# A change to a kernel

A Trainium2 kernel in raw Bass. Each change is traced through the code before it is run; then its result is given, and at the end why.

## The inputs

From the reference program:

~~~python
D_MODEL = 2048
BATCH = 1
SEQ = 256
DEPTH = 1
CONV_CH = 1024
CONV_K = 31
N_HEADS = 8
QK_NOPE = 128
QK_ROPE = 64
V_HEAD = 128
QK_HEAD = QK_NOPE + QK_ROPE
Q_LORA = 768
KV_LORA = 512
ATTN_CH = N_HEADS * V_HEAD
MIX_WIDTH = CONV_CH + ATTN_CH
IN_COLS = 2 * CONV_CH + Q_LORA + KV_LORA + QK_ROPE
ROPE_THETA = 10000.0
Q_BLOCK = 128
D_FF = ((8 * D_MODEL // 3 + 255) // 256) * 256
EPS = 1e-6
MIX_WIDTH_2 = D_MODEL
HEAD_DIM = 128
ATTN_WIDTH = MIX_WIDTH_2 // 2
ATTN_HEADS = ATTN_WIDTH // HEAD_DIM
KV_HEADS = 2
GQA_GROUP = ATTN_HEADS // KV_HEADS
WINDOW = 128
ATTN_BLOCK = 128
GLA_WIDTH = MIX_WIDTH_2 - ATTN_WIDTH
GLA_HEADS = 4
GLA_KEY_WIDTH = GLA_WIDTH // 2
GLA_DK = GLA_KEY_WIDTH // GLA_HEADS
GLA_DV = GLA_WIDTH // GLA_HEADS
GLA_DECAY_RANK = 16
GLA_GATE_NORMALIZER = 16.0
GLA_CHUNK = 64
D_FF_2 = 5632
CONV_WIDTH = 3
NORM_EPS = 1e-6
IN_TOTAL = sum(IN_WIDTHS)
_drawn_inputs = setup_inputs
def setup_inputs(seed=0):
    out = dict(first_inputs(seed))
    for name, value in second_inputs(seed + 1).items():
        if name != "x":
            out[name + "_2"] = value
    return out
def setup_inputs(seed=0):
    import zlib
    import numpy as np
    out = dict(_drawn_inputs(seed))
    spreads = {}
    factors = {'conv_ln_b': 3.958,
     'norm1_g_2': 5.277,
     'attn_q_norm_g_2': 8.0,
     'attn_k_norm_g_2': 8.0,
     'attn_sink_2': 8.0,
     'gla_ba_fwd_2': 7.547,
     'gla_ba_bwd_2': 7.451,
     'gla_out_norm_g_2': 8.0,
     'norm2_g_2': 5.915,
     'conv_b_2': 6.333}
    for name, (base, spread) in spreads.items():
        noise = np.random.default_rng([zlib.crc32(name.encode()), seed]).standard_normal(out[name].shape)
        drawn = base * np.exp(spread * noise) if base else spread * noise
        out[name] = __import__('jax').numpy.asarray(drawn.astype(out[name].dtype))
    for name, factor in factors.items():
        out[name] = (out[name] * factor).astype(out[name].dtype)
    return out
~~~

## The kernel

This version passes the check below. Parts that the changes do not touch are left out, as marked.

~~~python
from contextlib import ExitStack
import numpy as np
import concourse.bass as bass
from concourse import mybir
F32 = mybir.dt.float32
F32R = mybir.dt.float32r
I32 = mybir.dt.int32
ALU = mybir.AluOpType
ACT = mybir.ActivationFunctionType
X = mybir.AxisListType.X
P = 128
SEQ = 256
# ... lines 13 to 20 left out
CC = CONV // P
# ... lines 22 to 36 left out
THETA = 10000.0
HD = 128
KVH = 2
GH, DK, DV, RANK, CHUNK = 4, 128, 256, 16, 64
NCH = SEQ // CHUNK
Z2 = 4640
W2 = Z2 // 10
QA, KA, VA, QG, KG, VG, GG, LR = 0, 1024, 1280, 1536, 2048, 2560, 3584, 4608
B2_ORDER = [9, 3, 4, 5, 6, 7, 2, 1, 8, 0]
NORM_WARM = 16, 12
START_WARM = 8, 10
GLA0, GLA_STEP = 51, 5
MIX_FILL = 78
HEAD_ORDER = [4, 5, 6, 7, 0, 1, 2, 3]
PAIR_ORDER = [2, 3, 0, 1]
OUT2_TILES = ([(2, i) for i in range(3)] + [(3, i) for i in range(3)] + [(2, 3), (3, 3)]
              + [(0, i) for i in range(4)] + [(1, i) for i in range(4)])
XT4_ORDER = [4, 5, 6, 7, 0, 1, 2, 3]
SHAPES = []
def _phase(blocks, tiles, width):
    start = len(SHAPES)
    SHAPES.extend([(kc, width(b)) for b in range(blocks) for kc in tiles])
    return start
LATW = Z1 // 3
T_IN1 = _phase(GATES + 3, [2] * 8, lambda b: NB if b < GATES else LATW)
T_UQ = _phase(3, [2] * 3, lambda b: NB)
T_UKV = _phase(4, [2] * 2, lambda b: NB)
T_OUT1 = _phase(8, [2] * 4, lambda b: NB)
OUT1_TILES = ([(n, i) for i in range(4) for n in range(2)] + [(n, i) for n in range(2, 4) for i in range(4)]
              + [(n, i) for n in range(4) for i in range(4)])
SLOTS = 14
SLOT_TILE0 = T_UKV + 2
SLOT_TAPS = [2, 5, 6, 6] + [8] * 7 + [5, 4, 4]
ATT_END = [7, 8, 12, 16]
LN_MEAN, LN_VAR, LN_SPREAD, MIX_VAR = 10, 12, 13, 21
T_FF1 = _phase(2 * FB, [2] * 8, lambda b: NB)
DN_TILES = [2] * 20 + [1] * 4
T_DN1 = _phase(4, DN_TILES, lambda b: NB)
T_IN2 = _phase(10, [2] * 8, lambda b: W2)
T_OUT2 = _phase(8, [2] * 4, lambda b: NB)
T_FF2 = _phase(2 * FB, [2] * 8, lambda b: NB)
# ... lines 78 to 86 stand in the diff
    return T_DN2 + 2 * DN2_PAIRS * g + (2 * b + p if p < 2 else 2 * p + b)
def dn2_order(g):
    return [(0, 0), (1, 0), (0, 1), (1, 1)] + [(p, b) for p in range(2, DN2_PAIRS) for b in range(2)]
G_FF1 = 9
G_IN2 = G_FF1 + FB
G_FF2 = G_IN2 + 5
F_XT1, F_LAT, F_MIX1, F_XT2, F_FF1 = 0, 8, 13, 21, 29
F_XT3 = F_FF1
F_MIX2, F_XT4 = F_XT3 + 8, F_XT3 + 16
def tp_bank(F):
    return 4 + (F + (2 if F >= F_XT3 else 0)) % 4
GAINS = [("pre_mix_norm", KD), ("q_norm", QC), ("kv_norm", KVC), ("conv_b", CC), ("conv_ln_g", CC),
         ("conv_ln_b", CC), ("conv_out_norm", CC), ("attn_out_norm", CC), ("pre_ffn_norm", KD),
         ("norm1_g_2", KD), ("norm2_g_2", KD)]
G_AT, _n = {}, 0
for _name, _k in GAINS:
    G_AT[_name] = _n
    _n += _k
G_ROWS = _n
SMALL = len(GAINS) - 1 + 9
def build(nc, a, out):
    ctx = ExitStack()
    with ctx:
        def sb(name, shape, dt=F32):
            return ctx.enter_context(nc.sbuf_tensor(name, shape, dt))
        def overlay(tensors):
            inner = ExitStack()
            got = [inner.enter_context(nc.sbuf_tensor(n, s, d)) for n, s, d in tensors]
            inner.close()
            return got
        def sem(name):
            return ctx.enter_context(nc.semaphore(name))
        amax = sb("amax", [P, 2, 2, 4])
        asum = sb("asum", [P, 2, 2, 2])
        sinkb = sb("sinkb", [P, HEADS])
        ss = sb("ss", [P, 64])
        x_sb = sb("x_sb", [P, TOK, DM])
        raw = sb("raw", [P, RING, 2, NB])
        w_hi = sb("w_hi", [P, RING, 2, NB], F32R)
        w_lo = sb("w_lo", [P, RING, 2, NB], F32R)
        ident = sb("ident", [P, P])
# ... lines 128 to 198 left out
        hi_ready, lo_ready, tile_used = sem("hi_ready"), sem("lo_ready"), sem("tile_used")
# ... lines 200 to 207 left out
        dve_step, act_step, pool_step = sem("dve_step"), sem("act_step"), sem("pool_step")
# ... lines 209 to 222 left out
        row_sq, row_y, x_new = sem("row_sq"), sem("row_y"), sem("x_new")
# ... lines 224 to 227 left out
        comb_ready, comb_hi, comb_split, comb_used = sem("comb_ready"), sem("comb_hi"), sem("comb_split"), sem("comb_used")
        sums_ready, sums_hi, sums_split = sem("sums_ready"), sem("sums_hi"), sem("sums_split")
        first_copied, extra_free = sem("first_copied"), sem("extra_free")
# ... lines 231 to 242 left out
        def dn2_extra(g, n):
            return ps[:, 4 * (1 - g) + n, :]
# ... lines 245 to 396 left out
        def _(pool):
            count = [0]
            def step(ins):
                count[0] += 1
                ins.then_inc(pool_step, 1)
                pool.wait_ge(pool_step, count[0])
# ... lines 403 to 422 left out
            def rotate(part):
                _, h0, n, _, _ = QK_PARTS[part]
# ... lines 425 to 431 left out
                pool.wait_ge(qk_normed, part + 1)
# ... lines 433 to 437 left out
                pool.tensor_tensor(x2, r4, r1, ALU.add).then_inc(rope_ready, 1)
                pool.wait_ge(rope_ready, part + 2)
# ... lines 440 to 451 left out
        def _(pe):
# ... lines 453 to 939 left out
            for g in range(32):
# ... lines 941 to 949 left out
                elif 0 <= (g - 4) // 2 < HEADS:
# ... lines 951 to 999 left out
            def dn2_seven(g, p):
                n, k = seven_count(g, p), SUM_PAIRS.index(p)
                first, last = p == SEVEN[g][0], p == SEVEN[g][-1]
                ca, cb = dn2_tile(g, p, 0), dn2_tile(g, p, 1)
                pe.wait_ge(lo_ready, ca + 1)
                three(dn2_extra(g, 0), a_half(p, 0, 0), in_ring(ca, 0), first, last)
# ... lines 1006 to 1010 left out
                three(dn2_extra(g, 3), a_sum(k, 0), combined(0), first, last)
                three(dn2_extra(g, 2), a_sum(k, 1), combined(1), first, last).then_inc(comb_used, 1)
                pe.wait_ge(comb_split, 2 * n + 2)
                three(dn2_extra(g, 1), a_sum(k, 2), combined(2), first, last)
                three(dn2_bank(g, 1, 0), a_half(p, 1, 1), combined(3), False, False).then_inc(comb_used, 1)
# ... lines 1016 to 1028 left out
            for g in range(2):
                for p, b in dn2_order(g):
# ... lines 1031 to 1034 left out
                    if g == 1 and (p, b) == (0, 0):
                        pe.wait_ge(extra_free, 1)
                    if g == 1 and (p, b) == (SEVEN[1][0], 0):
# ... lines 1038 to 1040 left out
                    if p not in SEVEN[g]:
                        dn2_plain(g, p, b)
                    elif b == 0:
# ... lines 1044 to 1046 left out
        def _(act):
            done = [0]
# ... lines 1049 to 1055 left out
            def hi_upto(n):
                for g in range(done[0], n):
                    split_hi(g, 0)
                done[0] = max(done[0], n)
# ... lines 1060 to 1063 left out
            def step(ins):
                count[0] += 1
                ins.then_inc(act_step, 1)
                act.wait_ge(act_step, count[0])
# ... lines 1068 to 1273 left out
            def y_squares(n, ts=range(TOK)):
# ... lines 1275 to 1281 left out
                elif len(ts) == 1:
# ... lines 1283 to 1339 left out
            done[0] = T_DN1
# ... lines 1341 to 1349 left out
            done[0] = T_IN2
# ... lines 1351 to 1418 left out
            def part_squares(part):
                name, h0, n, p, _ = QK_PARTS[part]
                in_sbuf(act, p, G_IN2)
                in_sbuf(act, p - 1, G_IN2)
                if part >= 2:
                    act.wait_ge(sq_done, 7)
                base = (0, 4, 0, 4)[part]
# ... lines 1426 to 1439 left out
                    ins = act.activation(gb_flat[:, 3584 + t * DV:3584 + (t + 1) * DV],
                                         z2[:, t, QG + h * DV:QG + (h + 1) * DV], ACT.Square,
                                         accum_out=r_of(ss, "gla", t * GH + h, 1))
                    if h < GH - 1:
                        step(ins)
                if h == GH - 1:
                    ins.then_inc(sq_done, 1)
            def split_copy(F, pair_at, bank, after=None):
                act.wait_ge(tp_ready, F + 1)
                if after is not None:
                    act.wait_ge(tile_used, after)
                act.activation(hT_hi[:, 2 * pair_at:2 * pair_at + 2, :], ps[:, bank, :].rearrange("p (c s) -> p c s", c=2),
                               ACT.Copy).then_inc(tp_hi, 1)
            for g in range(43, 80):
                h, k = gla_slot(g - 2)
                if g % 8 == 3 and g > 43:
                    z2_block(g // 8 - 1)
                if k == 0 and 1 <= h <= GH:
                    gla_squares(h - 1)
                if k == 1 and 0 <= h < GH:
                    k_copy(h)
                if g == 60:
                    part_squares(0)
                if g == 68:
                    part_squares(1)
                if g == 76:
                    act.wait_ge(kpe_ready, 4)
                    act.activation(kaT[:].rearrange("p g s -> p (g s)"), ps[:, 6, :], ACT.Copy).then_inc(kpe_ready, 1)
                    for p in (0, 5, 8):
                        in_sbuf(act, p, G_IN2)
                    act.activation(z2[:, :, GG:GG + 2 * NB], z2[:, :, GG:GG + 2 * NB], ACT.Silu).then_inc(gate2_ready, 1)
                hi_upto(T_IN2 + g + 2)
            for g in range(32):
                if 0 <= g - 2 - (MIX_FILL - 80) < 4:
                    n = g - 2 - (MIX_FILL - 80)
                    split_copy(F_MIX2 + n, 4 + n, tp_bank(F_MIX2 + n), T_IN2 + 77 + n)
                if g == 3:
                    z2_block(9)
                if g % 4 == 2 and g // 4 < 4:
                    p = g // 4
                    act.wait_ge(at_T, HEADS + p + 1)
# ... lines 1481 to 1487 stand in the diff
                    i = (g - 5) // 2
                    if 0 <= i < HEADS:
                        act.wait_ge(at_PT, HEADS + i + 1)
                        if i >= 2:
                            act.wait_ge(at_PV, HEADS + i - 1)
                        act.activation(att2_p[:, i % 2].rearrange("p k s -> p (k s)"), ps[:, 6, :], ACT.Copy).then_inc(at_pT, 1)
                    if g % 4 == 1 and 0 <= (g - 9) // 4 < 4:
                        p = (g - 9) // 4
                        split_copy(F_MIX2 + 4 + p, PAIR_ORDER[p], 4)
                    i = (g - 3) // 2
                    if 0 <= i < HEADS:
                        e, h = i % 2, HEAD_ORDER[i]
                        act.wait_ge(at_max, HEADS + i + 1)
                        if i >= 2:
                            act.wait_ge(at_PT, HEADS + i - 1)
                        for t in range(TOK):
                            act.activation(amax[:, e, t, 3:4], sinkb[:, h:h + 1], ACT.Exp, bias=amax[:, e, t, 2:3])
                        for t in range(TOK):
                            ins = act.activation(att2_s[:, e, t, :], ps[:, 5, t * SEQ:(t + 1) * SEQ], ACT.Exp,
                                                 bias=amax[:, e, t, 2:3], scale=float(HD) ** -0.5,
                                                 accum_out=asum[:, e, 0, t:t + 1])
                        ins.then_inc(at_exp, 1)
                i = (g - 6) // 2
                if g % 2 == 0 and 0 <= i < HEADS:
                    e, h = i % 2, HEAD_ORDER[i]
                    act.wait_ge(at_PV, HEADS + i + 1)
                    act.wait_ge(at_sum, HEADS + i + 1)
                    for t in range(TOK):
                        ins = act.activation(z2[:, t, h * HD:(h + 1) * HD],
                                             ps[:, 7, e * SEQ + t * HD:e * SEQ + (t + 1) * HD], ACT.Copy,
                                             scale=asum[:, e, 1, t:t + 1])
                    ins.then_inc(at_out, 1)
                if g >= 29:
                    fill_hi(F_XT4 + g - 29, hT_hi, 2 * XT4_ORDER[g - 29], ("norm2_g_2", 2 * XT4_ORDER[g - 29]))
                hi_upto(min(T_OUT2 + g + 2, T_FF2))
            for n in range(3, 8):
                if n >= 4:
                    act.wait_ge(tile_used, T_FF2)
                fill_hi(F_XT4 + n, hT_hi, 2 * XT4_ORDER[n], ("norm2_g_2", 2 * XT4_ORDER[n]))
                hi_upto(T_FF2 + n + 1)
# ... lines 1528 to 1556 left out
                hi_tiles(T_FF2, 16 * j, 2, 3)
                copy2(j - 1, 1)
                hi_tiles(T_FF2, 16 * j, 3, 6)
                silu2(j - 1)
                hi_tiles(T_FF2, 16 * j, 6, 8)
                center2(j - 1, 1)
                hi_tiles(T_FF2, 16 * j, 8, 11)
                copy2(j, 0)
                hidden_hi(j - 1)
                hi_tiles(T_FF2, 16 * j, 11, 16)
            done[0] = T_DN2
            hi_upto(T_DN2 + 2)
            center2(FB - 1, 0)
            hi_upto(T_DN2 + 3)
            copy2(FB - 1, 1)
            hi_upto(T_DN2 + 6)
            silu2(FB - 1)
            hi_upto(T_DN2 + 8)
            center2(FB - 1, 1, val_end)
            hi_upto(T_DN2 + 11)
            hidden_hi(FB - 1)
            hi_upto(T_DN2 + 12)
            def second_chunk_hi(c):
                s = c % RING
                act.wait_ge(raw_landed[s], landed(c, 0))
                act.wait_ge(tile_used, c - RING + 1)
                act.activation(w_hi[:, s, 1, :], raw[:, s, 1, :], ACT.Copy).then_inc(hi_ready, 1)
            def sums_round(k):
                act.wait_ge(sums_ready, k + 1)
                hi = s_hi0 if k < 4 else s_hi1
                act.activation(hi[:, k % 4], a_sums[:], ACT.Copy).then_inc(sums_hi, 1)
            def comb_round(n):
                for i in range(2):
                    act.wait_ge(comb_ready, 2 * n + i + 1)
                    act.activation(w_comb_hi[:, 2 * i:2 * i + 2, :], w_comb[:, 2 * i:2 * i + 2, :], ACT.Copy).then_inc(comb_hi, 1)
            for g in range(2):
                for p, b in dn2_order(g):
                    c = dn2_tile(g, p, b)
                    if c < T_DN2 + 12:
                        continue
                    if b == 1 and p in SEVEN[g]:
# ... lines 1598 to 1609 stand in the diff
            done = [0]
            count = [0]
            def split_lo(c0, step):
                kc, width = SHAPES[c0]
                s = c0 % RING
                dve.wait_ge(hi_ready, c0 + 1 + step)
                dve.tensor_tensor(w_lo[:, s, :kc, :width], raw[:, s, :kc, :width],
                                  w_hi[:, s, :kc, :width].bitcast(F32), ALU.subtract).then_inc(lo_ready, 1)
            def lo_upto(n):
                for g in range(done[0], n):
                    split_lo(g, 0)
                done[0] = max(done[0], n)
            def lo_tiles(c0, step, lo, hi):
                for g in range(c0 + lo, c0 + hi):
                    split_lo(g, step)
            def step(ins):
                count[0] += 1
                ins.then_inc(dve_step, 1)
                dve.wait_ge(dve_step, count[0])
            def fill_lo(F, hi, lo, k, gain=None, apart=0):
                b = tp_bank(F)
                for i in range(2):
                    if apart and i == 0:
                        dve.wait_ge(first_hi, apart)
                    else:
                        dve.wait_ge(tp_hi, F + 1)
                    if apart and i:
                        b = tp_bank(F + 2)
                    src = ps[:, b, i * SEQ:(i + 1) * SEQ]
                    h = hi[:, k + i, :].bitcast(F32)
                    if gain:
                        at = G_AT[gain[0]] + gain[1] + i
                        ins = dve.scalar_tensor_tensor(out=lo[:, k + i, :], in0=src, scalar=gains[:, at:at + 1],
                                                       in1=h, op0=ALU.mult, op1=ALU.subtract)
                    else:
                        ins = dve.tensor_tensor(lo[:, k + i, :], src, h, ALU.subtract)
                    if apart and i == 0:
                        ins.then_inc(first_chunk, 1)
                ins.then_inc(tp_free, 1)
            def mean_sq(name, width, src=None):
                dve.tensor_scalar(r_of(ms, name), r_of(ss, name) if src is None else src, 1.0 / width, EPS, ALU.mult,
                                  ALU.add).then_inc(ms_ready, 1)
# ... lines 1652 to 1690 left out
            step(dve.tensor_scalar(tt[1], tt[1], ROUND, None, ALU.add))
            step(dve.tensor_scalar(tt[1], tt[1], -ROUND, None, ALU.add))
            lo_upto(14)
            for c in (C1, C2, C3):
                step(dve.scalar_tensor_tensor(out=tt[0], in0=tt[1], scalar=-c, in1=tt[0], op0=ALU.mult, op1=ALU.add))
            dve.tensor_scalar(tt[0], tt[0], PI_IN, -PI_IN, ALU.min, ALU.max).then_inc(trig_arg, 1)
            tap = [0]
            def taps(n):
                for _ in range(n):
# ... lines 1700 to 1710 left out
                    dve.scalar_tensor_tensor(out=cv[:, c, :], in0=uT[:, c, j:j + SEQ],
                                             scalar=convw[:, j * CC + c:j * CC + c + 1], in1=cv[:, c, :],
                                             op0=ALU.mult, op1=ALU.add).then_inc(conv_tap, 1)
                    tap[0] += 1
            for g in range(16, 56):
# ... lines 1716 to 1718 left out
                if g == 23:
                    dve.wait_ge(trig_abs, 1)
                    dve.tensor_scalar(tt[2], tt[1], -1.0, float(np.pi / 2), ALU.mult, ALU.add).then_inc(trig_arg, 1)
# ... lines 1722 to 1730 left out
            dve.tensor_scalar(ms[:, at:at + 2], ss[:, at:at + 2], 1.0 / QL, EPS, ALU.mult, ALU.add)
            dve.tensor_scalar(ms[:, at + 2:at + 4], ss[:, at + 2:at + 4], 1.0 / KVL, EPS, ALU.mult,
                              ALU.add).then_inc(ms_ready, 1)
# ... lines 1734 to 1736 left out
            def rope(dst, src, half, heads, at, tmp):
# ... lines 1738 to 1745 left out
                return dve.tensor_tensor(dst[:, :, :, half:2 * half], dst[:, :, :, half:2 * half], t1, ALU.add)
# ... lines 1747 to 1770 left out
            def attn1_max(h):
# ... lines 1772 to 1775 left out
                step(dve.tensor_tensor(att1_s[:, e, :], ps[:, 5, 0:3 * P], mask1[:], ALU.add))
# ... lines 1777 to 1802 left out
            def chunk_sum(src):
                step(dve.tensor_tensor(lnsq[:, 0:4, :], src[:, 0:4, :], src[:, 4:8, :], ALU.add))
                step(dve.tensor_tensor(lnsq[:, 0:2, :], lnsq[:, 0:2, :], lnsq[:, 2:4, :], ALU.add))
                dve.tensor_tensor(lnsq[:, 0, :], lnsq[:, 0, :], lnsq[:, 1, :], ALU.add).then_inc(ln_dve, 1)
# ... lines 1807 to 1811 left out
            sums = ps[:, 4, 0:SEQ].unsqueeze(1).to_broadcast([P, CC // 2, SEQ])
            for f in range(2):
                half = cv[:, CC // 2 * f:CC // 2 * (f + 1), :]
                dve.scalar_tensor_tensor(out=half, in0=sums, scalar=-1.0 / CONV, in1=half, op0=ALU.mult,
                                         op1=ALU.add).then_inc(ln_centre, 1)
            lo_upto(T_OUT1 + 13)
            for f in range(2):
                c = CC // 2 * f
                dve.wait_ge(ln_square, f + 1)
                step(dve.tensor_tensor(lnsq[:, c:c + 2, :], lnsq[:, c:c + 2, :], lnsq[:, c + 2:c + 4, :], ALU.add))
                step(dve.tensor_tensor(lnsq[:, c, :], lnsq[:, c, :], lnsq[:, c + 1, :], ALU.add))
            dve.tensor_tensor(lnsq[:, 0, :], lnsq[:, 0, :], lnsq[:, CC // 2, :], ALU.add).then_inc(ln_dve, 1)
# ... lines 1824 to 1849 left out
            def conv_half(n, ts=range(TOK)):
                in_sbuf(dve, 14 + n)
                for t in ts:
# ... lines 1853 to 1857 left out
                    dve.scalar_tensor_tensor(out=y, in0=ps[:, 2 * (n % 2) + t, :], scalar=r_of(rstd, "conv", t, 1),
                                             in1=y, op0=ALU.mult, op1=ALU.add).then_inc(y_ready, 1)
# ... lines 1860 to 1873 left out
            def first_blocks_mean(name):
                sums = ss4.rearrange("p (t n) -> p t n", t=TOK)[:, :, 0:3]
                step(dve.tensor_reduce(r_of(ss, name), sums, X, ALU.add))
                step(dve.tensor_scalar(r_of(ms, name), r_of(ss, name), 1.0 / DM, EPS, ALU.mult, ALU.add))
# ... lines 1878 to 1903 left out
            def new_x(name, y, c_next, F, gain, last_gain, gain_at):
                dve.scalar_tensor_tensor(out=r_of(ms, name), in0=ss4.rearrange("p (t n) -> p t n", t=TOK)[:, :, 3],
                                         scalar=1.0 / DM, in1=r_of(ms, name), op0=ALU.mult, op1=ALU.add).then_inc(ms_ready, 1)
                for n in range(9):
# ... lines 1908 to 1911 left out
                    if n < 8:
                        for t in range(TOK):
                            x = x_sb[:, t, n * 2 * P:(n + 1) * 2 * P]
                            ins = dve.scalar_tensor_tensor(out=x, in0=y(t, n), scalar=r_of(rstd, name, t, 1), in1=x,
                                                           op0=ALU.mult, op1=ALU.add)
# ... lines 1917 to 1958 left out
            done[0] = T_DN1
# ... lines 1960 to 1975 left out
            done[0] = T_IN2
# ... lines 1977 to 1983 left out
            new_x("dn1", lambda t, n: y_dn[:, (2 * n + t) * 2 * P:(2 * n + t + 1) * 2 * P], T_IN2, F_XT3, "norm1_g_2",
                  last_gain, 0)
            dve.memset(lrT[:], 1.0).then_inc(consts_ready, 1)
            lo_upto(T_IN2 + 10)
            dve.wait_ge(sq_done, 5)
            mean_sq("x2", DM)
            lo_upto(T_IN2 + 19)
            dve.wait_ge(gl_mm, 2)
            for d in range(2):
                for t in range(TOK):
                    g = gb[:, 0, d, t * NB:(t + 1) * NB]
                    ins = dve.tensor_scalar(g, ps[:, 4 + 2 * d + t, :], -1.0, None, ALU.mult)
            step(ins)
            lo_upto(T_IN2 + 20)
            for d in range(2):
                for t in range(TOK):
                    g = gb[:, 0, d, t * NB:(t + 1) * NB]
                    ins = dve.tensor_tensor(g, ps[:, 4 + 2 * d + t, :], g, ALU.min)
            ins.then_inc(gl_dve, 1)
            lo_upto(T_IN2 + 23)
            dve.wait_ge(gl_act, 3)
            for d in range(2):
                for t in range(TOK):
                    g = gb[:, 0, d, t * NB:(t + 1) * NB]
                    ins = dve.scalar_tensor_tensor(out=g, in0=ps[:, 4 + 2 * d + t, :], scalar=0.0, in1=g,
                                                   op0=ALU.min, op1=ALU.subtract)
            ins.then_inc(gl_dve, 1)
            lo_upto(T_IN2 + 32)
            dve.wait_ge(gl_act, 4)
            for d in range(2):
                b = gb[:, 1, d, :].rearrange("p (g s) -> p g s", s=CHUNK)
                ref, last = (CHUNK // 2, CHUNK - 1) if d == 0 else (CHUNK // 2 - 1, 0)
                for i, r in ((0, ref), (3, last)):
                    ins = dve.tensor_tensor(fac[:, d, i].rearrange("p h (c s) -> p (h c) s", s=CHUNK), b,
                                            b[:, :, r:r + 1].to_broadcast([P, GH * NCH, CHUNK]), ALU.subtract)
                ins.then_inc(fac_diff, 1)
                lo_upto(T_IN2 + 33 + d)
            lo_upto(T_IN2 + 38)
            dve.wait_ge(gl_act, 5)
            for d in range(2):
# ... lines 2024 to 2031 stand in the diff
                if h >= 1:
                    dve.wait_ge(g_O, h)
                for d in range(2):
                    ins = dve.copy_predicated(at_sb[:], gmask[:, d, :].unsqueeze(1).to_broadcast([P, TOK, P]),
                                              ps[:, 4, 2 * d * P:2 * (d + 1) * P].rearrange("p (t s) -> p t s", t=TOK))
                    if d == 0:
                        step(ins)
                ins.then_inc(g_at, 1)
            def gla_states(h, d):
                dve.wait_ge(g_SS, 2 * h + d + 1)
                if h >= 1:
                    dve.wait_ge(g_O, h)
                for n in range(3):
                    c = n if d == 0 else 3 - n
                    new = gla_sum(d, c)
                    if n == 0:
                        ins = dve.tensor_copy(state[:, d, 0, :], new)
                    else:
                        ins = dve.scalar_tensor_tensor(out=state[:, d, n, :], in0=state[:, d, n - 1, :],
                                                       scalar=decay[:, d, h * NCH + c:h * NCH + c + 1], in1=new,
                                                       op0=ALU.mult, op1=ALU.add)
                    if n < 2:
                        step(ins)
                ins.then_inc(g_st, 1)
            def gla_out(h):
                dve.wait_ge(g_O, h + 1)
                dve.tensor_copy(z2[:, :, QG + h * DV:QG + (h + 1) * DV], ps[:, 5, :].rearrange("p (t n) -> p t n", t=TOK))\
                   .then_inc(g_o, 1)
            def part_norm(part):
                name, h0, n, _, gain = QK_PARTS[part]
                dve.wait_ge(late_landed, 16 * 7)
                dve.wait_ge(rstd_ready, r_count(name))
                for t in range(TOK):
                    for h in range(n):
                        q = z2[:, t, (h0 + h) * HD:(h0 + h + 1) * HD]
                        ins = dve.scalar_tensor_tensor(out=q, in0=q, scalar=r_of(rstd, name, t * n + h, 1),
                                                       in1=gqk[:, gain, :], op0=ALU.mult, op1=ALU.mult)
                ins.then_inc(qk_normed, 1)
            step(dve.memset(at_sb[:], 0.0))
            for g in range(42, 80):
# ... lines 2072 to 2081 left out
                if g == 63:
                    part_norm(0)
# ... lines 2084 to 2086 left out
                if g == 71:
                    part_norm(1)
# ... lines 2089 to 2096 left out
                            o = z2[:, t, QG + h * DV:QG + (h + 1) * DV]
                            ins = dve.scalar_tensor_tensor(out=o, in0=o, scalar=r_of(rstd, "gla", t * GH + h, 1),
                                                           in1=gla_g[:], op0=ALU.mult, op1=ALU.mult)
                    step(ins)
                if g in (77, 78):
                    dve.wait_ge(gate2_ready, 1)
                    for h in range(2 * (g - 77), 2 * (g - 77) + 2):
                        o = z2[:, :, QG + h * DV:QG + (h + 1) * DV]
                        dve.tensor_tensor(o, o, z2[:, :, GG + h * DV:GG + (h + 1) * DV], ALU.mult).then_inc(mix2_ready, 1)
                lo_upto(T_IN2 + g + 2)
            def split_rest(F, pair_at, bank):
                dve.wait_ge(tp_hi, F + 1)
                dve.tensor_tensor(hT_lo[:, 2 * pair_at:2 * pair_at + 2, :], ps[:, bank, :].rearrange("p (c s) -> p c s", c=2),
                                  hT_hi[:, 2 * pair_at:2 * pair_at + 2, :].bitcast(F32), ALU.subtract).then_inc(tp_free, 1)
            def half_add(end, b, sem_done):
                dve.wait_ge(tile_used, end)
                x = x_sb[:, :, cols(b)]
                p = 2 * (b % 2)
                dve.tensor_tensor(x, ps[:, p:p + 2, :], x, ALU.add).then_inc(sem_done, 1)
            for g in range(32):
                if 0 <= g - 2 - (MIX_FILL - 80) < 4:
                    n = g - 2 - (MIX_FILL - 80)
                    split_rest(F_MIX2 + n, 4 + n, tp_bank(F_MIX2 + n))
                i = (g - 3) // 2
                if g % 2 == 1 and 0 <= i < HEADS:
                    e, h = i % 2, HEAD_ORDER[i]
                    dve.wait_ge(at_S, HEADS + i + 1)
                    if i >= 2:
                        dve.wait_ge(at_out, HEADS + i - 1)
                    step(dve.tensor_tensor(ps[:, 5, P:3 * P], ps[:, 5, P:3 * P], mask2[:, P:3 * P], ALU.add))
                    step(dve.tensor_reduce(amax[:, e, :, 0:1], ps[:, 5, :].rearrange("p (t s) -> p t s", t=TOK), X, ALU.max))
                    step(dve.tensor_scalar(amax[:, e, :, 1:2], amax[:, e, :, 0:1], float(HD) ** -0.5, sinkb[:, h:h + 1],
                                           ALU.mult, ALU.max))
                    dve.tensor_scalar(amax[:, e, :, 2:3], amax[:, e, :, 1:2], -1.0, None, ALU.mult).then_inc(at_max, 1)
                i = (g - 4) // 2
                if g % 2 == 0 and 0 <= i < HEADS:
                    e = i % 2
                    dve.wait_ge(at_exp, HEADS + i + 1)
                    step(dve.tensor_tensor(asum[:, e, 1, :], asum[:, e, 0, :], amax[:, e, :, 3], ALU.add))
                    dve.reciprocal(asum[:, e, 1, :], asum[:, e, 1, :]).then_inc(at_sum, 1)
                if g == 4:
# ... lines 2138 to 2149 stand in the diff
                if g == 26:
                    half_add(T_OUT2 + 24, 3, x_new)
                if g == 30:
                    half_add(T_OUT2 + 28, 0, x_new)
                if g >= 29:
                    fill_lo(F_XT4 + g - 29, hT_hi, hT_lo, 2 * XT4_ORDER[g - 29], ("norm2_g_2", 2 * XT4_ORDER[g - 29]))
                lo_upto(min(T_OUT2 + g + 2, T_FF2))
            fill_lo(F_XT4 + 3, hT_hi, hT_lo, 2 * XT4_ORDER[3], ("norm2_g_2", 2 * XT4_ORDER[3]))
            lo_upto(T_FF2 + 1)
            half_add(T_OUT2 + 32, 1, x_new)
            for n in range(4, 8):
                lo_upto(T_FF2 + n - 1)
                fill_lo(F_XT4 + n, hT_hi, hT_lo, 2 * XT4_ORDER[n], ("norm2_g_2", 2 * XT4_ORDER[n]))
            lo_upto(T_FF2 + 10)
            dve.wait_ge(sq_done, 11)
            mean_sq("x3", DM)
            lo_upto(T_FF2 + 12)
            dve.wait_ge(gemm_free[0], G_FF2 + 1)
            for n in range(4):
                lo_upto(T_FF2 + 13 + n)
                ins = turn_strips(gate_T[:], raw_s, 4 * n, 4 * n + 4)
            ins.then_inc(gate_turned, 1)
            def value_strips(j, dst, n):
                if n == 0:
                    dve.wait_ge(gemm_free[1], G_FF2 + 1 + j)
                ins = turn_strips(dst[:], raw_s, 4 * n, 4 * n + 4)
                if n == 3:
                    ins.then_inc(value_turned, 1)
            def taps2(j, half, val=val_T):
                dst = cg if half == 0 else cval
                n = 0
                for f in range(2):
                    dve.wait_ge(ct_center, 4 * j + 2 * half + f + 1)
                    for c in range(2 * f, 2 * f + 2):
                        k = 4 * j + c + FC * half
                        src = val[:, c, :] if half else gate_T[:, c, :]
                        ins = dve.scalar_tensor_tensor(out=dst[:, c, 1:SEQ], in0=src[:, 0:SEQ - 1],
                                                       scalar=conv2[:, 0, bass.ts(k, 1)], in1=dst[:, c, 1:SEQ],
                                                       op0=ALU.mult, op1=ALU.add)
                        ins.then_inc(conv2_step, 1)
                    for c in range(2 * f, 2 * f + 2):
# ... lines 2191 to 2193 left out
                        ins = dve.scalar_tensor_tensor(out=dst[:, c, 0:SEQ - 1], in0=src[:, 1:SEQ],
                                                       scalar=conv2[:, 2, bass.ts(k, 1)], in1=dst[:, c, 0:SEQ - 1],
                                                       op0=ALU.mult, op1=ALU.add)
# ... lines 2197 to 2224 left out
            done[0] = T_DN2
# ... lines 2226 to 2232 left out
            product2(FB - 1)
            lo_upto(T_DN2 + 12)
            hidden_lo(FB - 1)
            def second_chunk_lo(c):
                s = c % RING
                dve.wait_ge(hi_ready, c + 1)
                dve.tensor_tensor(w_lo[:, s, 1, :], raw[:, s, 1, :], w_hi[:, s, 1, :].bitcast(F32),
                                  ALU.subtract).then_inc(lo_ready, 1)
            def sums(k):
                p = SUM_PAIRS[k]
                step(dve.tensor_tensor(a_full[:].rearrange("p (c t) s -> p c (t s)", c=2), aT_hi[:, 2 * p:2 * p + 2, :].bitcast(F32),
                                       aT_lo[:, 2 * p:2 * p + 2, :].bitcast(F32), ALU.add))
                a11, a21, a12, a22 = (a_full[:, i, :] for i in range(4))
                s1, s3, s2, s4 = (a_sums[:, i, :] for i in range(4))
                dve.tensor_tensor(s3, a11, a21, ALU.subtract)
                step(dve.tensor_tensor(s1, a21, a22, ALU.add))
                step(dve.tensor_tensor(s2, s1, a11, ALU.subtract))
                dve.tensor_tensor(s4, a12, s2, ALU.subtract).then_inc(sums_ready, 1)
            def sums_rest(k):
                dve.wait_ge(sums_hi, k + 1)
                hi, lo = (s_hi0, s_lo0) if k < 4 else (s_hi1, s_lo1)
                dve.tensor_tensor(lo[:, k % 4], a_sums[:], hi[:, k % 4].bitcast(F32), ALU.subtract).then_inc(sums_split, 1)
            def combine(g, p):
                n = seven_count(g, p)
                sa, sb_ = dn2_tile(g, p, 0) % RING, dn2_tile(g, p, 1) % RING
                for b in range(2):
                    c = dn2_tile(g, p, b)
                    dve.wait_ge(raw_landed[c % RING], landed(c, 0))
                if n:
                    dve.wait_ge(comb_used, 2 * n - 1)
                t1, t3, t2, t4 = (w_comb[:, i, :] for i in range(4))
                dve.tensor_tensor(t1, raw[:, sb_, 0, :], raw[:, sa, 0, :], ALU.subtract)
                dve.tensor_tensor(t3, raw[:, sb_, 1, :], raw[:, sb_, 0, :], ALU.subtract).then_inc(comb_ready, 1)
                dve.wait_ge(comb_ready, 2 * n + 1)
                if n:
                    dve.wait_ge(comb_used, 2 * n)
                step(dve.tensor_tensor(t2, raw[:, sb_, 1, :], t1, ALU.subtract))
                dve.tensor_tensor(t4, raw[:, sa, 1, :], t2, ALU.subtract).then_inc(comb_ready, 1)
            def comb_rest(n):
                for i in range(2):
# ... lines 2273 to 2290 stand in the diff
            for g in range(2):
                for p, b in dn2_order(g):
# ... lines 2293 to 2317 stand in the diff
            half_row(1, 0, 1).then_inc(row_y, 1)
            dve.wait_ge(tile_used, T_END - 2)
            half_row(1, 1, 0).then_inc(row_y, 1)
            dve.wait_ge(tile_used, T_END)
            half_row(1, 1, 1).then_inc(row_y, 1)
_INS = ["x", "positions", "pre_mix_norm", "w_in", "q_norm", "w_uq", "kv_norm", "w_ukv", "conv_w", "conv_b",
        "conv_ln_g", "conv_ln_b", "conv_out_norm", "attn_out_norm", "w_out", "post_mix_norm", "pre_ffn_norm",
        "w_gate", "w_up", "w_down", "post_ffn_norm", "norm1_g_2", "w_in_2", "attn_q_norm_g_2",
        "attn_k_norm_g_2", "attn_sink_2", "gla_wa2_fwd_2", "gla_ba_fwd_2", "gla_wa2_bwd_2", "gla_ba_bwd_2",
        "gla_out_norm_g_2", "w_out_2", "norm2_g_2", "w_up_2", "conv_w_2", "conv_b_2", "w_down_2"]
def inverse_frequencies():
    f = np.float32
    one = f(THETA) ** (-np.arange(0, ROPE, 2, dtype=f) / f(ROPE))
    two = f(1.0) / (f(THETA) ** (np.arange(HD // 2, dtype=f) / f(HD // 2)))
    return np.concatenate([one, two]).astype(f)[None, :]
def kernel(**inputs):
    import concourse.bacc as _bacc
    from concourse.bass_utils import run_bass_kernel_spmd as _run
    nc = _bacc.Bacc("TRN2", target_bir_lowering=False, num_devices=1)
    arrays = {f"in_{name}": np.ascontiguousarray(inputs[name]) for name in _INS}
    arrays["in_inv_freq"] = inverse_frequencies()
    aps = {name[3:]: nc.dram_tensor(name, v.shape, mybir.dt.from_np(v.dtype), kind="ExternalInput").ap()
           for name, v in arrays.items()}
    out = nc.dram_tensor("out_0", (1, SEQ, DM), F32, kind="ExternalOutput").ap()
    build(nc, aps, out)
    r = _run(nc, [arrays], core_ids=[0])
    return r.results[0]["out_0"]
~~~

## The check

Each version is built for the chip and then run in the instruction-level simulator with its race detector on. The run must end, and the outputs must be finite and agree with the reference within bounds. A version can fail by a data race, a semaphore race, a deadlock, NaN or inf, wrong values, a read of memory that it has not written, or a refusal by the build. The simulator fills memory that was never written with NaN and refuses most reads of bytes that still belong to an earlier tile.

## Change 1, to the kernel above

~~~diff
--- before.py
+++ after.py
@@ -78,9 +78,9 @@
 DN2_PAIRS = FC // 2
 T_DN2 = _phase(4, [2] * DN2_PAIRS, lambda b: NB)
 T_END = len(SHAPES)
-SEVEN = [[7, 10, 13, 16, 19], [3, 5, 7, 10, 13, 16, 19]]
-SUM_PAIRS = [7, 10, 13, 16, 19, 3, 5]
-SUM_AT = {6: 0, 8: 1, 11: 2, 14: 3, 17: 4, 20: 5, 21: 6}
+SEVEN = [[7, 9, 12, 14, 16], [3, 7, 9, 12, 14, 16, 18]]
+SUM_PAIRS = [7, 9, 12, 14, 16, 3, 18]
+SUM_AT = {(0, 6): 0, (0, 8): 1, (0, 10): 2, (0, 13): 3, (0, 15): 4, (0, 18): 5, (1, 12): 6}
 def seven_count(g, p):
     return sum(q < p for q in SEVEN[g]) + (len(SEVEN[0]) if g else 0)
 def dn2_tile(g, p, b):
@@ -1481,7 +1481,7 @@
                     if p >= 2:
                         act.wait_ge(at_S, HEADS + 2 * p - 2)
                     act.activation(att2_q[:, p % 2].rearrange("p k s -> p (k s)"), ps[:, 4, :], ACT.Copy).then_inc(at_qk, 1)
-                if g == 3:
+                if g == 4:
                     part_squares(2)
                     part_squares(3)
                 if g % 2 == 1:
@@ -1598,12 +1598,12 @@
                         second_chunk_hi(c)
                     else:
                         split_hi(c, 0)
-                    if g == 0 and b == 1 and p in SUM_AT:
-                        sums_round(SUM_AT[p])
+                    if b == 1 and (g, p) in SUM_AT:
+                        sums_round(SUM_AT[g, p])
                     if b == 1 and p in SEVEN[g]:
                         comb_round(seven_count(g, p))
-                    if b == 1 and p == SEVEN[g][-1]:
-                        act.wait_ge(comb_used, 2 * seven_count(g, p) + 2)
+                    if (p, b) == (SEVEN[g][-1] + 3, 0):
+                        act.wait_ge(comb_used, 2 * seven_count(g, p))
                         act.activation(w_comb[:, 0, :], dn2_extra(g, 0), ACT.Copy).then_inc(first_copied, 1)
         @block.vector
         def _(dve):
@@ -2024,8 +2024,7 @@
                 dve.wait_ge(fac_exp, d + 1)
                 for i, src in enumerate((qT2, kT2, qT2, kT2)):
                     ins = dve.tensor_tensor(fac[:, d, i], fac[:, d, i], src[:], ALU.mult)
-                    if i % 2 == 0:
-                        lo_upto(done[0] + 1)
+                    lo_upto(done[0] + 1)
                 ins.then_inc(fac_ready, 1)
             def gla_mask(h):
                 dve.wait_ge(g_AT, h + 1)
@@ -2138,12 +2137,12 @@
                     dve.wait_ge(sq_done, 10)
                     mean_sq("qb", HD)
                     mean_sq("qc", HD)
-                if g in (5, 6):
-                    part_norm(g - 3)
+                if g in (5, 7):
+                    part_norm(2 + g // 7)
                 if g % 4 == 1 and 0 <= (g - 9) // 4 < 4:
                     p = (g - 9) // 4
                     split_rest(F_MIX2 + 4 + p, PAIR_ORDER[p], 4)
-                if g % 4 == 2 and 1 <= g // 4 <= 4:
+                if g in (7, 10, 14, 18):
                     half_add(T_OUT2 + 4 * (g // 4), g // 4 - 1, half_added)
                 if g == 24:
                     half_add(T_OUT2 + 23, 2, x_new)
@@ -2273,18 +2272,22 @@
                     dve.wait_ge(comb_hi, 2 * n + i + 1)
                     dve.tensor_tensor(w_comb_lo[:, 2 * i:2 * i + 2, :], w_comb[:, 2 * i:2 * i + 2, :],
                                       w_comb_hi[:, 2 * i:2 * i + 2, :].bitcast(F32), ALU.subtract).then_inc(comb_split, 1)
-            def extra_add(g):
-                dve.wait_ge(first_copied, g + 1)
+            def extra_add(g, part):
                 x = [[x_sb[:, t, cols(2 * g + b)] for b in range(2)] for t in range(TOK)]
                 u1, u2, u3, u4 = (w_comb[:, i, :] for i in range(4))
-                dve.tensor_tensor(x[0][0], x[0][0], u1, ALU.add)
-                step(dve.tensor_tensor(u2, dn2_extra(g, 1), u1, ALU.add))
-                dve.tensor_tensor(u4, dn2_extra(g, 3), u2, ALU.add)
-                step(dve.tensor_tensor(u3, dn2_extra(g, 2), u2, ALU.add))
-                dve.tensor_tensor(x[0][1], x[0][1], u4, ALU.add)
-                dve.tensor_tensor(x[1][0], x[1][0], u3, ALU.add)
-                step(dve.tensor_tensor(u1, dn2_extra(g, 3), u3, ALU.add))
-                dve.tensor_tensor(x[1][1], x[1][1], u1, ALU.add).then_inc(extra_free, 1)
+                if part == 0:
+                    dve.wait_ge(first_copied, g + 1)
+                    dve.tensor_tensor(x[0][0], x[0][0], u1, ALU.add)
+                    step(dve.tensor_tensor(u2, dn2_extra(g, 1), u1, ALU.add))
+                elif part == 1:
+                    dve.tensor_tensor(u4, dn2_extra(g, 3), u2, ALU.add)
+                    step(dve.tensor_tensor(u3, dn2_extra(g, 2), u2, ALU.add))
+                elif part == 2:
+                    dve.tensor_tensor(x[0][1], x[0][1], u4, ALU.add)
+                    dve.tensor_tensor(x[1][0], x[1][0], u3, ALU.add)
+                    step(dve.tensor_tensor(u1, dn2_extra(g, 3), u3, ALU.add))
+                else:
+                    dve.tensor_tensor(x[1][1], x[1][1], u1, ALU.add).then_inc(extra_free, 1)
             def half_row(g, t, b):
                 x = x_sb[:, t, cols(2 * g + b)]
                 return dve.tensor_tensor(x, dn2_bank(g, t, b), x, ALU.add)
@@ -2293,25 +2296,28 @@
                     c = dn2_tile(g, p, b)
                     if c < T_DN2 + 12:
                         continue
-                    if b == 0 and g == 0 and p in SUM_AT:
-                        sums(SUM_AT[p])
+                    if b == 0 and (g, p) in SUM_AT:
+                        sums(SUM_AT[g, p])
                     if b == 0 and p in SEVEN[g]:
                         combine(g, p)
                     if b == 1 and p in SEVEN[g]:
                         second_chunk_lo(c)
                     else:
                         split_lo(c, 0)
-                    if b == 1 and g == 0 and p in SUM_AT:
-                        sums_rest(SUM_AT[p])
+                    if b == 1 and (g, p) in SUM_AT:
+                        sums_rest(SUM_AT[g, p])
                     if b == 1 and p in SEVEN[g]:
                         comb_rest(seven_count(g, p))
-                    if b == 1 and p == SEVEN[g][-1] + 1:
-                        extra_add(g)
+                    part = 2 * (p - SEVEN[g][-1] - 3) + b - 1
+                    if part in range(4):
+                        extra_add(g, part)
                     if g == 1 and (p, b) == (1, 0):
                         for n in range(2):
                             dve.wait_ge(tile_used, dn2_tile(0, DN2_PAIRS - 1, n) + 1)
                             half_row(0, 0, n)
                             half_row(0, 1, n).then_inc(row_y, 1)
+            for part in range(2 * (18 - SEVEN[1][-1]) + 1, 4):
+                extra_add(1, part)
             dve.wait_ge(first_half, 3)
             half_row(1, 0, 0)
             dve.wait_ge(first_half, 4)
~~~

### Trace

1. Hunks in order.
 - Tables: `SEVEN`, `SUM_PAIRS`, and `SUM_AT` now keyed by (g, p); these set the tiles, w_comb rounds and s_hi/s_lo slots.
 - ACT: `part_squares(2)`, `(3)` move from g=3 to g=4 (ss, sq_done).
 - ACT, down phase: sums rounds keyed by (g, p). The copy of extra bank 0 into `w_comb[:, 0]` moves to three pairs after the last seven-product pair (comb_used, first_copied).
 - DVE `fac` loop: one `lo_upto` per i, not every second (lo_ready, w_lo).
 - DVE: `part_norm` at g=5 and 7; first `half_add` at g=7 (banks 0-1, half_added).
 - DVE: `extra_add` is cut into four parts, spread over tiles and a tail (w_comb, banks, x_sb, extra_free).

2. Tables. 5632/256 gives DN2_PAIRS = 22, so pairs are 0..21. Tiles below T_DN2+12 are skipped, so g=0 starts at p=6. Sums: k=0 at (0,6) for pair 7, k=1 at (0,8) for 9, k=2 at (0,10) for 12, k=3 at (0,13) for 14, k=4 at (0,15) for 16, k=5 at (0,18) for pair 3 of g=1, k=6 at (1,12) for pair 18 of g=1. Each round precedes its pair. Slots are k%4: 0..3 in s_hi0 and 0,1,2 in s_hi1, seven as before. `a_sums` is rewritten only after `sums_rest` passed `sums_hi`, so reuse is ordered after ACT's read of it; the `step` on the `a_full` add that opens `sums` covers DVE's own read in `sums_rest`. PE's waits on sums_split are in left-out lines; whether one asks for all seven at the start of g=1 cannot be read.

3. `part_squares` at g=4. DVE at g=4 waits `sq_done, 10`. ACT reaches that point after its g=3 exp, which needs at_max from DVE g=3, already behind. No cycle appears in the printed lines. `2 + g // 7` gives 2 at g=5 and 3 at g=7.

4. `half_add` at 7, 10, 14, 18: g//4 = 1, 2, 3, 4, so ends +4, +8, +12, +16 and blocks 0..3, unchanged. Can DVE at g=7 stall PE at tile 8? Before it DVE waits at_S HEADS+3 and at_out HEADS+1. The latter comes from ACT g=6. The split of tile 8 already stood after the same at_S wait at g=7, so PE's scores had to precede tile 8's lo_ready wait before the change too. The exact place of PE's half_added wait is left out; the printed lines show no cycle.

5. `fac` loop. Starting at T_IN2+38, eight calls reach +46, formerly +42. Tile 45's hi is made by ACT at g=44 through `hi_upto(T_IN2 + 46)`. `gla_slot(41)` and `(42)` precede GLA0=51, so no GLA work blocks ACT at g=43 or 44. The later `lo_upto(T_IN2+44)` is an empty range. It holds on the printed lines.

6. ACT copy of extra 0. For g=0 it stands at (19,0): seven_count(0,19)=5, wait 10. For g=1 at (21,0): 12, wait 24. Two increments per seven-product pair give exactly 10 and 24. The second increment is on the product after extras 0, 3, 2, 1 were written, and PE had waited for `comb_split, 2 * n + 2`, so `w_comb` is free and the extra banks are complete. The Trainium skill states that matmuls complete in program order.

7. Parts of `extra_add`. g=0, last=16: p=19 b=1 gives part 0, p=20 gives 1 and 2, p=21 b=0 gives 3, b=1 gives 4 and is outside. g=1, last=18: p=21 b=1 gives part 0, then the tail `range(1, 4)` runs 1, 2, 3. All four run once per g. Part 0 waits `first_copied, g + 1`, given by ACT earlier in the tile order. PE waits `extra_free, 1` before g=1; it is given at (0,21,0). No hang.

8. Values across part boundaries. u2, u3 and the second u1 each end in `step`, so the next part reads finished data. u4 stands before the stepped u3. Arithmetic matches the old body.

9. Is x_sb safe between `extra_add` and `half_row` for g=0? Part 3 writes x[1][1] at (21,0) without a step, and the old `sums(6)` with its steps at p=21 has gone. After it, DVE splits (0,21,1). PE takes that tile after lo_ready, and DVE waits `tile_used, dn2_tile(0, 21, 1) + 1` before `half_row(0, 1, 1)`. The split's completion follows part 3 in the engine's queue, so this chain orders the pair.

10. The same question for g=1. Formerly `extra_add(1)` ran at (20,1), ahead of the splits of pair 21, and `tile_used, T_END` carried the same ordering through lo_ready. Now the last split is that of (21,1), and parts 0..3 follow it. Part 3 is `dve.tensor_tensor(x[1][1], x[1][1], u1, ALU.add).then_inc(extra_free, 1)`, with x[1][1] = `x_sb[:, 1, cols(3)]`. The following lines are `wait_ge(first_half, 3)`, `half_row(1, 0, 0)`, `wait_ge(first_half, 4)`, `half_row(1, 0, 1)`, `wait_ge(tile_used, T_END - 2)`, `half_row(1, 1, 0)`, `wait_ge(tile_used, T_END)`, `half_row(1, 1, 1)`. The last reads and rewrites x[1][1].

11. Does a wait there imply part 3 finished? PE's final tiles need lo_ready up to T_END, satisfied by splits issued before part 3. The only printed PE wait on extra_free is for 1, at (1,0,0); the second increment has no printed waiter. No `step` follows part 3. Nothing printed orders the write with the later read and write except DVE's own queue.

12. Is queue order enough? The Trainium skill on the Vector engine says that its DRAIN does not make a same-engine read-after-write safe and asks for a semaphore. It also records that one intervening DVE op removed the stale read on silicon, and three `half_row` instructions intervene, so hardware values may come out right. The detector, however, judges by ordering, and the printed same-engine dependences carry a step or a semaphore chain.

13. x[0][1] and x[1][0] in part 2 are followed by `step(u1)`, and x[0][0] in part 0 by `step(u2)`, so those halves are ordered. Only x[1][1] is left.

14. Weighing: the left-out sums_split wait is an open but unsupported hang risk. The unordered x[1][1] pair at the tail exists on every schedule. The forecast is a data race on `x_sb[:, 1, cols(3)]` between part 3 of `extra_add(1, ...)` and `half_row(1, 1, 1)`.

Verdict before the run: it fails with a data race (chance of passing: 27 in 100).

### Result

The version failed with a data race.

~~~text
RaceCondition: Single-core race (core 0)
READ(x_sb) without proper synchronization with prior op WRITE(x_sb) which is DVE instruction #2303, but this READ is only synchronized with DVE instructions through #2302.
Prior Instruction I-13470 : DVE TensorTensor wait:S[dve_step]>=141 out=[dt.float32@x_sb_set+3584:[[4096, 128], [1, 512]]] in=[dt.float32@x_sb_set+3584:[[4096, 128], [1, 512]], dt.float32@w_comb_set:[[2048, 128], [1, 512]]] op=AluOpType.add  update:S[extra_free]++1
Current Instruction I-13478 : DVE TensorTensor wait:S[tile_used]>=753 out=[dt.float32@x_sb_set+3584:[[4096, 128], [1, 512]]] in=[dt.float32@ps_set+3584:[[4096, 128], [1, 512]], dt.float32@x_sb_set+3584:[[4096, 128], [1, 512]]] op=AluOpType.add  update:S[row_y]++1
~~~

## Trying a fix

Steps 10 to 12 found it: DVE #2303, I-13470, is part 3 of `extra_add(1, 3)`; I-13478 is `half_row(1, 1, 1)`, synchronized only through #2302. A DVE wait on `extra_free` for `g + 1`, inside part 3, supplies completion and covers both groups.

~~~diff
--- before.py
+++ after.py
@@ -2289,4 +2289,5 @@
                 else:
                     dve.tensor_tensor(x[1][1], x[1][1], u1, ALU.add).then_inc(extra_free, 1)
+                    dve.wait_ge(extra_free, g + 1)
             def half_row(g, t, b):
                 x = x_sb[:, t, cols(2 * g + b)]
~~~

Part 3 runs once per group, so `extra_free` reaches 1 and then 2, and each wait asks only for an increment already issued; no deadlock follows. The second increment comes after DVE's wait for the first. The later `half_row` is then ordered after the write. The remaining risk is a fault in the final row stores or a value error that this race hid; the reported instructions stand close to the end, so it weighs little. Chance of passing: 90 in 100.

The patched version passed the check.

The run confirms that waiting on `extra_free` closes the reported race and that no other fault was hidden behind it; the patched version was not run on a chip. It cures the fault but adds more order than needed: the g=0 wait doubles the chain of step 9, whose pair the failing run had passed unreported. At g=1 the wait also stands ahead of three `half_row` calls that do not touch x[1][1]; it could stand directly before `half_row(1, 1, 1)`.

## Why change 1 failed

The deciding rule is the one that the detector's message applies: a same-engine read after a write needs a synchronization, and queue order does not count. The Trainium skill's Vector engine page likewise says that the DRAIN does not make such a read safe.

Before the change the whole `extra_add(1)` stood ahead of the last splits, whose chain to `tile_used` covered its unstepped write.

On a chip (not run) harm is unlikely: one intervening DVE op removed the stale read there, and three intervene here.

The trace in hindsight. The forecast was right. Steps 10 and 11 decided it, and they hold: no printed wait ties part 3's write to the last `half_row`.

Step 5 guessed at `gla_slot`, whose body is left out. Steps 9 to 11 rested on PE's `lo_ready` wait for the plain tiles, also left out. Step 4 left open the unprinted place of PE's `half_added` wait.

The patched version keeps every hunk of the change and passes, so in the simulator the doubts over `sums_split`, the moved `half_add` and the extra `lo_upto` calls are settled for the hunks together. The hang that step 14 left open does not occur. The chain of step 9 is supported by the failing run, which had no wait there and went past that pair to the later one; the patched run does not test it alone.

To carry over. When work is moved past the last instruction whose semaphore chain covered its write, check each unstepped write in it against later reads of those bytes, on the same engine as well as on others; here the tail's final `x_sb` write lost the chain through `lo_ready` and `tile_used`.
